# A change to a kernel

A Trainium2 kernel in raw Bass. Each change is traced through the code before it is run; then its result is given, and at the end why.

## The inputs

From the reference program:

~~~python
D_MODEL = 1024
BATCH = 1
SEQ = 512
DEPTH = 2
GRID_W = 64
CTX_LEN = 256
N_MIXERS = 2
EXPAND = 2
D_BRANCH = EXPAND * D_MODEL
FNET_GROUPS = 8
FNET_GROUP_DIM = D_BRANCH // FNET_GROUPS
RET_QK_DIM = 256
RET_HEADS = D_MODEL // RET_QK_DIM
RET_V_DIM = D_BRANCH // RET_HEADS
RET_CHUNK = 128
RET_IN_DIM = 2 * RET_HEADS * RET_QK_DIM + 2 * D_BRANCH
ROPE_BASE = 10000.0
EPS = 1e-6
N_FNET_LAYERS = (DEPTH + 1) // 2
N_RET_LAYERS = DEPTH // 2
kernel_name = 'hybrid_fnet_retention_dit_trunk'
_drawn_inputs = setup_inputs
def setup_inputs(seed: int = 0) -> dict:
    key = jax.random.key(seed)
    ks = jax.random.split(key, 16)
    f32 = jnp.float32
    nrm = lambda k, s: jax.random.normal(k, s, f32)
    return {
        'x': nrm(ks[0], (BATCH, SEQ, D_MODEL)),
        'c': nrm(ks[1], (BATCH, D_MODEL)),
        'ctx': nrm(ks[2], (BATCH, CTX_LEN, D_MODEL)),
        'c_ctx': nrm(ks[3], (D_MODEL,)),
        'norm_g': 1.0 + 0.02 * nrm(ks[4], (DEPTH, D_MODEL)),
        'ada_w': nrm(ks[5], (DEPTH, D_MODEL, 3 * D_MODEL)) * (0.5 * D_MODEL ** -0.5),
        'ada_b': 0.01 * nrm(ks[6], (DEPTH, 3 * D_MODEL)),
        'fnet_w_in': nrm(ks[7], (N_FNET_LAYERS, D_MODEL, 2 * D_BRANCH)) * D_MODEL ** -0.5,
        'fnet_w_out': nrm(ks[8], (N_FNET_LAYERS, D_BRANCH, D_MODEL)) * D_BRANCH ** -0.5,
        'ret_w_in': nrm(ks[9], (N_RET_LAYERS, D_MODEL, RET_IN_DIM)) * D_MODEL ** -0.5,
        'ret_w_out': nrm(ks[10], (N_RET_LAYERS, D_BRANCH, D_MODEL)) * D_BRANCH ** -0.5,
        'ret_decay': (-5.0 - jnp.arange(RET_HEADS, dtype=f32))[None, None, :]
                     + 0.1 * nrm(ks[11], (N_RET_LAYERS, 2, RET_HEADS)),
        'final_g': 1.0 + 0.02 * nrm(ks[12], (D_MODEL,)),
    }
def setup_inputs(seed=0):
    import zlib
    import numpy as np
    out = dict(_drawn_inputs(seed))
    spreads = {}
    factors = {'norm_g': 6.865, 'ada_b': 4.977, 'final_g': 2.888}
    for name, (base, spread) in spreads.items():
        noise = np.random.default_rng([zlib.crc32(name.encode()), seed]).standard_normal(out[name].shape)
        drawn = base * np.exp(spread * noise) if base else spread * noise
        out[name] = __import__('jax').numpy.asarray(drawn.astype(out[name].dtype))
    for name, factor in factors.items():
        out[name] = (out[name] * factor).astype(out[name].dtype)
    return out
~~~

## The kernel

This version passes the check below. Parts that the changes do not touch are left out, as marked.

~~~python
from contextlib import ExitStack
import numpy as np
import concourse.bass as bass
from concourse import mybir
F32 = mybir.dt.float32
F32R = mybir.dt.float32r
I32 = mybir.dt.int32
ALU = mybir.AluOpType
ACT = mybir.ActivationFunctionType
P = 128
D = 1024
KT = D // P
LAT, CTX = 512, 256
TOK = LAT + CTX
TT = TOK // P
DB = 2048
FT = DB // P
GROUPS, GDIM = 8, 256
HEADS, QK, DV = 4, 256, 512
# ... lines 20 to 30 left out
SLOT_Z = SLOT_U + 2 * (GROUPS - 1)
Z_PER = 6
SLOT_OUT0 = SLOT_Z + Z_PER * GROUPS
SLOT_HEAD = SLOT_OUT0 + 2 * KT
HEAD_PER = 12
SLOT_OUT1 = SLOT_HEAD + HEAD_PER * HEADS
SLOTS = SLOT_OUT1 + 2 * KT
RAW_BUFS = 3
CHUNKS = 4 + GROUPS
V_BANK = (0, 2, 3, 4, 5, 1)
POOL_TILES = 3
DONE0 = 4
SPLIT0 = 6
PHASES = {
# ... lines 45 to 51 left out
def raw_at(phase, n):
    _, bufs, first, before = PHASES[phase]
# ... lines 54 to 83 left out
def build(nc, x_lat, x_ctx, x_rows, small_in, decay_in, stream, tables_in, rope_in, out):
    ctx = ExitStack()
    with ctx:
        def sb(name, shape, dt=F32):
            return ctx.enter_context(nc.sbuf_tensor(name, shape, dt))
        def sem(name):
            return ctx.enter_context(nc.semaphore(name))
# ... lines 91 to 95 left out
        xreg = sb("xreg", [P, 2 * KT * NF])
        gate = sb("gate", [P, FT * TOK])
        raw = sb("raw", [P, RAW_BUFS, SLOT])
        small = sb("small", [P, 88])
        csf = sb("csf", [P, 2 * KT])
        mod_t = sb("mod_t", [P, 4 * CHUNKS, 4])
        mod0 = sb("mod0", [P, 16, 2])
# ... lines 103 to 108 stand in the diff
        dki = sb("dki", [P, 8], I32)
        dist = sb("dist", [P, 512 + NF])
        banks = ctx.enter_context(nc.psum_tensor("banks", [P, 8 * 512], F32))
        def bank(b, n=512, off=0, parts=P):
            return banks[0:parts, 512 * b + off:512 * b + off + n]
# ... lines 114 to 117 left out
        h_hi = hreg[:, 0:KT * TOK].rearrange("p (k t) -> p k t", k=KT)
        h_lo = hreg[:, KT * TOK:2 * KT * TOK].rearrange("p (k t) -> p k t", k=KT)
        xl, xc = xreg[:, 0:KT * LAT], xreg[:, KT * LAT:KT * TOK]
        TAIL = 8192
        sq_t = gate[:, TAIL:TAIL + 2 * TOK].rearrange("p (b n) -> p b n", b=2)
        cos_t = gate[:, TAIL + 1536:TAIL + 2048]
# ... lines 124 to 129 stand in the diff
        x3 = xl.rearrange("p (k t) -> p k t", k=KT)
        xc3 = xc.rearrange("p (k t) -> p k t", k=KT)
        x_tok = gate[:, 0:TT * D].rearrange("p (t n) -> p t n", t=TT)
        xs = [hreg[:, TT * D * i:TT * D * (i + 1)].rearrange("p (t n) -> p t n", t=TT)
              for i in range(2)]
        xf = gate[:, TT * D:2 * TT * D].rearrange("p (k n) -> p k n", k=KT)
# ... lines 136 to 142 stand in the diff
        tables = [wreg[:, TABLE_COLS * i:TABLE_COLS * (i + 1)] for i in range(2)]
        at = [0]
        def take(a, b):
            v = wreg[:, at[0]:at[0] + a * b].rearrange("p (a b) -> p a b", a=a)
# ... lines 147 to 160 left out
        tok_ss, tok_rstd = dist[:, TOK:TOK + TT], dist[:, TOK + 8:TOK + 8 + TT]
        shift0 = dist[:, TOK + 16:TOK + 32].rearrange("p (k v) -> p k v", v=2)
        q_f = gate[:, TT * D + P + 2 * TOK:TT * D + P + 2 * TOK + NF]
        def g0(kk, part):
# ... lines 165 to 171 left out
        def g1(kk, part):
# ... lines 173 to 188 left out
        g_final = small[:, 32:40]
# ... lines 190 to 193 left out
        s_x = [sem(f"x_tokens_in{i}") for i in range(TT)]
        s_raw = [sem(f"raw_in{i}") for i in range(RAW_BUFS)]
        s_xt, s_rope, s_out = sem("x_columns_in"), sem("rope_in"), sem("out_stored")
        s_xl2, s_xc2 = sem("xl_again"), sem("xc_again")
        s_row = sem("nyq_row_in")
        ones_set, ident4_set, ident_set = sem("ones_set"), sem("ident4_set"), sem("ident_set")
        eps_set = sem("eps_set")
        hi_done, split_done, slot_done = sem("hi_done"), sem("split_done"), sem("slot_done")
# ... lines 202 to 205 left out
        tok_sq, tok_root, tok_rstd_done = sem("tok_sq_done"), sem("tok_root_done"), sem("tok_rstd")
# ... lines 207 to 211 left out
        hf_hi, hf_lo = sem("h_transform_hi"), sem("h_transform_lo")
# ... lines 213 to 215 left out
        u_done, q_copied, ds_done = sem("u_done"), sem("q_copied"), sem("ds_done")
        nyq_mm, nyq_vec = sem("nyq_mm"), sem("nyq_vec")
        z_done, gated = sem("z_done"), sem("gated")
        ghi, glo = sem("g_hi_done"), sem("g_lo_done")
# ... lines 220 to 225 stand in the diff
        step, rest_done, ln_done = sem("vector_step"), sem("rest_done"), sem("ln_done")
        turned, summed = sem("turned"), sem("turn_summed")
        qkhi, qklo = sem("qk_hi_done"), sem("qk_lo_done")
        z1_done, vhi, vlo = sem("z1_done"), sem("v_hi_done"), sem("v_lo_done")
# ... lines 230 to 237 left out
        gained, out_vec, out_pool = sem("gained"), sem("out_vec"), sem("out_pool")
        block = ctx.enter_context(nc.Block())
        @block.sync
        def _(sp):
            def load(phase, n, t):
                bufs = PHASES[phase][1]
                buf = raw_at(phase, n)[0]
                sp.wait_ge(split_done, 2 * t + (2 - 2 * bufs + SPLIT0))
                sp.dma_start(raw[:, buf, :], stream[t]).then_inc(s_raw[buf], 16)
            sp.dma_start(small[:, :], small_in).then_inc(s_small, 16)
            sp.dma_start(dk[:, 0, :], decay_in.partition_broadcast(P)).then_inc(s_decay, 16)
            sp.dma_start(xreg[:, 0:FEAT_COLS], tables_in[:, 0:FEAT_COLS]).then_inc(s_feat, 16)
            for t in range(2):
                load("start", t, t)
            for t in range(TT):
# ... lines 253 to 255 left out
                sp.dma_start(x_tok[:, t, :], x_rows[t]).then_inc(s_x[t], 16)
# ... lines 257 to 264 left out
            with sp.Fori(0, KT) as j:
                for n in range(2):
                    load("out0", n, 2 * j + (SLOT_OUT0 + n))
            with sp.Fori(0, HEADS) as h:
                for n in range(HEAD_PER):
                    load("head", n, HEAD_PER * h + (SLOT_HEAD + n))
# ... lines 271 to 285 stand in the diff
            def link(instruction):
                steps[0] += 1
                instruction.then_inc(pool_step, 1)
                pool.wait_ge(pool_step, steps[0])
            def decay_first():
                d = [dk[:, i, :] for i in range(10)]
                tt = lambda o, a, b, op: link(pool.tensor_tensor(o, a, b, op))
# ... lines 293 to 309 left out
                pool.tensor_scalar(d[7], d[3], -1.0, 1.0, ALU.mult, ALU.add).then_inc(rest_done, 1)
# ... lines 311 to 329 left out
            pool.memset(ones[:, :], 1.0).then_inc(ones_set, 1)
            pool.memset(ident4[:, :], 0.0).then_inc(ident4_set, 1)
            pool.wait_ge(ident4_set, 1)
            pool.affine_select(out=ident4[:, :], in_=ident4[:, :], compare_op=ALU.not_equal,
                               fill=1.0, base=0, pattern=[[-1, 4]],
# ... lines 335 to 341 left out
            pool.wait_ge(xs_lo, TT)
            pool.dma_start(tmp_t[:, :, 0:LAT],
                           x_lat.rearrange("p (k t) -> p k t", k=KT)).then_inc(s_xt, 16)
            pool.dma_start(tmp_t[:, :, LAT:TOK],
                           x_ctx.rearrange("p (k t) -> p k t", k=KT)).then_inc(s_xt, 16)
            def nyquist_weights(g):
                pool.wait_ge(wf_lo, KT * g + KT)
                for part in range(2):
# ... lines 350 to 359 stand in the diff
            pool.wait_ge(rstd_row, 1)
            for k in range(KT):
                pool.tensor_tensor(tmp_t[:, k, :], tmp_t[:, k, :], rstd0, ALU.mult).then_inc(x_normed, 1)
                pool.wait_ge(x_normed, k + 1)
                for v, (a, b) in enumerate(((0, LAT), (LAT, TOK))):
                    pool.tensor_scalar(tmp_t[:, k, a:b], tmp_t[:, k, a:b], amul[:, 0, k, v:v + 1],
                                       mod0[:, k, v:v + 1], ALU.mult, ALU.add).then_inc(h_made, 1)
# ... lines 367 to 397 left out
            pool.wait_ge(glo, FT)
            pool.dma_start(gate[:, TAIL + 1536:TAIL + 2560], rope_in).then_inc(s_rope, 16)
            pool.wait_ge(rstd_done, 1)
# ... lines 401 to 404 left out
            pool.wait_ge(rstd_done, 2)
# ... lines 406 to 409 left out
            def norm_head(h):
                for i in range(1, 4):
# ... lines 412 to 414 left out
                    pool.tensor_tensor(head_rstd, head_rstd, p_f[:, i % 2, :],
                                       ALU.add).then_inc(oacc, 1)
# ... lines 417 to 421 left out
            def head(h, first):
                if not first:
                    norm_head(h - 1)
                def sums(n):
# ... lines 426 to 428 left out
                    pool.tensor_tensor(turn[2], turn[2], turn[3], ALU.add).then_inc(summed, 1)
                sums(0)
                if not first:
                    gate_head(h - 1)
                sums(1)
            head(0, True)
            with pool.Fori(1, HEADS) as h:
# ... lines 436 to 446 stand in the diff
                buf, landed = raw_at(phase, n)
                act.wait_ge(s_raw[buf], raw_step(phase, per) * i + landed if per else landed)
                for a in range(2):
                    c = slice(a * SLOT // 2, (a + 1) * SLOT // 2)
                    act.wait_ge(slot_done, 2 * t + (a + 1 - 4 + DONE0))
                    act.activation(ring[:, n % 2, 0, c], raw[:, buf, c], ACT.Copy).then_inc(hi_done, 1)
            def wf_hi_tiles(g, s):
                for r in range(4 * s, 4 * s + 4):
                    act.wait_ge(wf_mm, KT * g + r + 1)
                    act.activation(wf[0][:, r, :], bank(4 + r % 4, WCOLS), ACT.Copy).then_inc(wf_hi, 1)
            act.wait_ge(s_small, 16)
            act.activation(csf[:, :], small[:, 0:16], ACT.Silu).then_inc(csf_done, 1)
            act.wait_ge(s_feat, 16)
            act.activation(tables[0][:, 0:FEAT_COLS], xreg[:, 0:FEAT_COLS],
                           ACT.Copy).then_inc(tab_hi, 1)
            hi("start", 0, 0)
            hi("start", 1, 1)
            def x_root(t):
# ... lines 465 to 470 left out
                act.activation(tok_rstd[:, t:t + 1], tok_ss[:, t:t + 1], ACT.Sqrt, scale=1.0 / D,
                               bias=eps[:, :]).then_inc(tok_root, 1)
# ... lines 473 to 477 left out
            for t in range(2, TT):
                x_root(t)
                if t > 3:
                    act.wait_ge(tok_rstd_done, t)
                    act.activation(xs[0][:, t - 1, :], x_tok[:, t - 1, :], ACT.Copy,
                                   scale=tok_rstd[:, t - 1:t]).then_inc(xs_hi_act, 1)
            hi("start", 2, 2)
            hi("start", 3, 3)
            for k in range(KT):
                act.wait_ge(dft_done, k + 1)
                b = bank(2 * (k % 2) + 1)
                for dst, src, n in ((NF, 0, HALF - 2), (HALF, LAT // 2, CHALF),
                                    (NF + HALF - 2, LAT // 2 + CHALF, CHALF - 2)):
                    act.activation(xf[:, k, dst:dst + n], b[:, src:src + n],
                                   ACT.Copy).then_inc(sine_out, 1)
# ... lines 493 to 500 left out
            for k in range(KT):
                for v, kind, a, src, n in TRANSFORM_PARTS:
                    act.activation(hf[0][kind][:, k, a:a + n], xf[:, k, src:src + n], ACT.Copy,
                                   scale=amul[:, 0, k, v:v + 1]).then_inc(hf_hi, 1)
# ... lines 505 to 520 left out
            act.activation(rstd0, banks[:, 2 * 512:2 * 512 + TOK], ACT.Copy).then_inc(rstd_row, 1)
# ... lines 522 to 526 left out
            for k in range(KT):
                act.wait_ge(h_made, 2 * k + 2)
                act.activation(h_hi[:, k, :], tmp_t[:, k, :], ACT.Copy).then_inc(hhi_done, 1)
            def g_hi(kk):
                act.wait_ge(gated, 8 * (kk // 2) + 8)
                act.activation(g0(kk, 0), gate0[:, kk, :], ACT.Copy).then_inc(ghi, 1)
            def gates(jj, q, split=None, last=False):
# ... lines 534 to 544 left out
                if split is not None:
                    act.wait_ge(gated, 8 * split + 8)
                    for half in range(2):
                        act.activation(g0_hi_at(2 * split + half), one(gate0, 2 * split + half),
                                       ACT.Copy).then_inc(ghi, 1)
# ... lines 550 to 557 left out
                g_hi(kk)
            hi("out0", 2, SLOT_OUT0 + 2)
            hi("out0", 3, SLOT_OUT0 + 3)
            g_hi(14)
# ... lines 562 to 569 stand in the diff
                    act.activation(one(tmp_t[:, :, a:b], m), one(x, m), ACT.Copy,
                                   scale=one(amul[:, 1, :, v:v + 1], m)).then_inc(scaled, 1)
            act.wait_ge(mods, 2)
            act.wait_ge(glo, FT)
            x1_tile(0, 0)
            x1_tile(1, 1)
            with act.Fori(1, 3) as jj:
                for q in range(2):
                    hi("out0", 4 + 2 * q + 2 - 4, 4 * jj + (SLOT_OUT0 + 2 * q + 2), jj, 4)
                    hi("out0", 4 + 2 * q + 3 - 4, 4 * jj + (SLOT_OUT0 + 2 * q + 3), jj, 4)
                    x1_tile(2 * jj + q, q)
            hi("out0", 14, SLOT_OUT0 + 14)
# ... lines 582 to 594 stand in the diff
                else:
# ... lines 596 to 605 stand in the diff
                for i in range(4):
                    act.wait_ge(pv_done, 6 * h + 6)
                    if i == 3:
                        act.wait_ge(oacc, 3 * h + 1)
                    dst = head_rstd if i == 0 else p_f[:, i % 2, :]
                    act.activation(dst, bank(2 + i), ACT.Square).then_inc(osq, 1)
            def o_root(h):
                act.wait_ge(oss, h + 1)
                act.activation(head_rstd, bank(6), ACT.Sqrt, scale=1.0 / DV,
                               bias=eps[:, :]).then_inc(oroot, 1)
            def g1_hi(kk):
# ... lines 617 to 620 left out
                act.activation(g1(kk, 0), gate1[:, kk, :], ACT.Copy).then_inc(ghi, 1)
            def head(h, first=False, last=False):
                def used(s):
# ... lines 624 to 627 left out
                def turned_hi(n, dst):
                    for i in range(2):
                        act.wait_ge(summed, 4 * h + 2 * n + i + 1)
                        act.activation(dst[:, i, 0:LAT], turn[2 * i],
                                       ACT.Copy).then_inc(qkhi, 1)
# ... lines 633 to 645 left out
                act.activation(k_s[0][:, 0, LAT:TOK], bank(3, CTX), ACT.Copy).then_inc(qkhi, 1)
                act.activation(k_s[0][:, 1, LAT:TOK], bank(5, CTX), ACT.Copy).then_inc(qkhi, 1)
# ... lines 648 to 659 left out
                for t in range(TT):
                    act.activation(v_s[0][:, t, :], bank(V_BANK[t]), ACT.Copy).then_inc(vhi, 1)
                if last:
                    act.wait_ge(ogated, 12)
                for t in range(TT):
# ... lines 665 to 670 left out
                    act.activation(p_s[0][:, t % 2, :], p_f[:, t % 2, :],
                                   ACT.Copy).then_inc(phi, 1)
# ... lines 673 to 681 left out
            act.activation(dk[:, 1, 0:1], eps[:, :], ACT.Sqrt).then_inc(warm, 1)
# ... lines 683 to 692 left out
            def x2_sq(m, q):
                act.wait_ge(x1_done, m + (2 * KT + 1 + 4))
                act.wait_ge(acc_done, m + (2 * KT + 4))
                act.activation(sq_t[:, q, 0:LAT], one(x3, m), ACT.Square).then_inc(sq_done, 1)
            x2_sq(0, 0)
            x2_sq(1, 1)
            with act.Fori(1, 3) as jj:
                for q in range(2):
                    hi("out1", 2 * q + 2, 4 * jj + (SLOT_OUT1 + 2 * q + 2), jj, 4)
                    hi("out1", 2 * q + 3, 4 * jj + (SLOT_OUT1 + 2 * q + 3), jj, 4)
                    x2_sq(2 * jj + q, q)
            hi("out1", 14, SLOT_OUT1 + 14)
            hi("out1", 15, SLOT_OUT1 + 15)
            x2_sq(6, 0)
            for m in range(POOL_TILES):
# ... lines 708 to 717 stand in the diff
            def link(instruction):
                steps[0] += 1
                instruction.then_inc(step, 1)
                dve.wait_ge(step, steps[0])
            def lo(phase, n, t):
                buf = raw_at(phase, n)[0]
                for a in range(2):
                    c = slice(a * SLOT // 2, (a + 1) * SLOT // 2)
                    dve.wait_ge(hi_done, 2 * t + (a + 1))
                    dve.tensor_tensor(ring[:, n % 2, 1, c], raw[:, buf, c],
                                      f32(ring[:, n % 2, 0, c]), ALU.subtract).then_inc(split_done, 1)
# ... lines 729 to 737 left out
            def copy_rows(c, used):
                dve.wait_ge(slot_done, 2 * used + (2 + DONE0))
                dve.wait_ge(rows_tr, c + 1)
                dve.tensor_copy(rows, bank(7, parts=4)).then_inc(rows_done, 1)
# ... lines 742 to 751 left out
            def multiplier(layer, scale):
                g = g_norm[layer].unsqueeze(2).to_broadcast([P, KT, 2])
                link(dve.tensor_scalar(scale, scale, 1.0, 0.0, ALU.add, ALU.add))
                dve.tensor_tensor(amul[:, layer, :, :], scale, g, ALU.mult).then_inc(mods, 1)
# ... lines 756 to 758 left out
            dve.sem_inc(x1_done, 4)
            dve.sem_inc(acc_done, 3)
            dve.memset(eps[:, :], EPS).then_inc(eps_set, 1)
# ... lines 762 to 830 left out
            for k in range(KT):
                for v, kind, a, src, size in TRANSFORM_PARTS:
                    n += 1
                    dve.wait_ge(hf_hi, n)
                    dve.scalar_tensor_tensor(out=hf[1][kind][:, k, a:a + size],
# ... lines 836 to 838 left out
                                             op1=ALU.subtract).then_inc(hf_lo, 1)
# ... lines 840 to 846 left out
            def u_group(g, n, phase):
                sum_diff(g)
                wf_lo_tiles(g + 1, 0)
                lo(phase, n, 2 * g + (SLOT_U + 2))
# ... lines 851 to 858 stand in the diff
                u_group(g, 0, "u")
            u_group(GROUPS - 2, 0, "z")
            sum_diff(GROUPS - 1)
            dve.wait_ge(nyq_mm, 1)
            dve.tensor_copy(nyq_p, bank(2, NF, parts=GROUPS)).then_inc(nyq_vec, 1)
# ... lines 864 to 867 left out
            def gates(jj, q, split=None, first=False, last=False):
# ... lines 869 to 878 left out
                if split is not None:
                    for half in range(2):
                        kk = 2 * split + half
                        dve.wait_ge(ghi, kk + 1)
                        dve.tensor_tensor(g0_lo_at(kk), one(gate0, kk), f32(g0_hi_at(kk)),
                                          ALU.subtract).then_inc(glo, 1)
# ... lines 885 to 891 left out
            def g_lo(kk):
                dve.wait_ge(ghi, kk + 1)
                dve.tensor_tensor(g0(kk, 1), gate0[:, kk, :], f32(g0(kk, 0)),
                                  ALU.subtract).then_inc(glo, 1)
# ... lines 896 to 902 left out
            multiplier(1, mod1[:, 2 * KT:3 * KT, :])
            g_lo(14)
            g_lo(15)
            lo("out0", 4, SLOT_OUT0 + 4)
            lo("out0", 5, SLOT_OUT0 + 5)
            dve.wait_ge(glo, FT)
# ... lines 909 to 922 stand in the diff
                                      ALU.add).then_inc(acc_done, 1)
            for m in range(2):
                x1_tile(m, (bank(m), bank(2, CTX, CTX * m)), SLOT_OUT0 + 3)
            for m in range(2):
                x1_squares(m, m)
            with dve.Fori(1, 3) as jj:
                for q in range(2):
                    lo("out0", 2 * q + 2, 4 * jj + (SLOT_OUT0 + 2 * q + 2))
                    lo("out0", 2 * q + 3, 4 * jj + (SLOT_OUT0 + 2 * q + 3))
# ... lines 932 to 953 stand in the diff
                dve.scalar_tensor_tensor(out=h_lo[:, k, a:b], in0=tmp_t[:, k, a:b],
                                         scalar=mod1[:, 8 + k, v:v + 1], in1=f32(h_hi[:, k, a:b]),
                                         op0=ALU.add, op1=ALU.subtract).then_inc(hlo_done, 1)
# ... lines 957 to 965 stand in the diff
                h1_low(k, 1, LAT, TOK)
            def o_rstd(h):
                dve.wait_ge(oroot, h + 1)
                dve.reciprocal(head_rstd, head_rstd).then_inc(orstd, 1)
            def o_norm(h, first, end):
# ... lines 971 to 976 left out
            def last_norm():
                dve.wait_ge(orstd, HEADS)
                for i in range(4):
                    if i == 2:
                        dve.wait_ge(ogated, FT - 3)
# ... lines 982 to 985 left out
                    if i % 2:
                        dve.wait_ge(onorm, FT - 3 + i)
                        dve.tensor_tensor(gate1[:, FT - 4 + i, :], gate1[:, FT - 4 + i, :],
                                          p_f[:, 1, :], ALU.mult).then_inc(vec_gated, 1)
            def g1_lo(kk):
                dve.wait_ge(ghi, FT + kk + 1)
                dve.tensor_tensor(g1(kk, 1), gate1[:, kk, :], f32(g1(kk, 0)),
                                  ALU.subtract).then_inc(glo, 1)
            def head(h, first=False, last=False):
                lf, nlb = dk[:, 9, bass.ds(h, 1)], dk[:, 8, bass.ds(h + 4, 1)]
                def used(s):
# ... lines 997 to 1000 left out
                def turns(n, a, b):
                    for dst, src, w in ((0, a, cos_t), (1, b, sin_t), (2, a, sin_t), (3, b, cos_t)):
                        dve.tensor_tensor(turn[dst], bank(src), w, ALU.mult).then_inc(turned, 1)
                def part_lo(n, dst, src):
                    dve.wait_ge(qkhi, 6 * h + n)
                    dve.tensor_tensor(dst[1], src, f32(dst[0]), ALU.subtract).then_inc(qklo, 1)
# ... lines 1007 to 1095 left out
            dve.wait_ge(ogated, FT - 2)
            dve.wait_ge(vec_gated, 2)
            dve.memset(acc_t[:, 0:LAT], 0.0).then_inc(acc_done, 1)
            def x2_tile(m, b, used):
                dve.wait_ge(slot_done, 2 * used + (2 + DONE0))
                dve.scalar_tensor_tensor(out=one(x3, m), in0=bank(b),
                                         scalar=one(mod1[:, :, 0:1], m + 24), in1=one(x3, m),
                                         op0=ALU.mult, op1=ALU.add).then_inc(x1_done, 1)
            def x2_squares(m, q):
                dve.wait_ge(sq_done, m + (2 * KT + 1))
                dve.wait_ge(acc_done, m + (2 * KT + 5))
                dve.tensor_tensor(acc_t[:, 0:LAT], acc_t[:, 0:LAT], sq_t[:, q, 0:LAT],
                                  ALU.add).then_inc(acc_done, 1)
            for m in range(2):
                x2_tile(m, m, SLOT_OUT1 + 3)
            for m in range(2):
                x2_squares(m, m)
            with dve.Fori(1, 3) as jj:
                for q in range(2):
                    lo("out1", 2 * q + 2, 4 * jj + (SLOT_OUT1 + 2 * q + 2))
# ... lines 1116 to 1134 stand in the diff
                pe.matmul(out, left[0], right[0], start=start, stop=False)
                pe.matmul(out, left[0], right[1], start=False, stop=False)
                return pe.matmul(out, left[1], right[0], start=False, stop=stop)
            def split(t, half):
                pe.wait_ge(split_done, 2 * t + (half + 1 + SPLIT0))
            def part_of(par, col, n=P):
                return tuple(ring[:, par, part, col:col + n] for part in range(2))
            def h_part(k, a, b):
                return h_hi[:, k, a:b], h_lo[:, k, a:b]
            def project(par, t, chunks):
                for half in range(2):
# ... lines 1146 to 1149 left out
                    last.then_inc(slot_done, 1)
            def group_ends(shared, i, tile):
                return (not shared or i == 0 or tile == 0), (not shared or i == 0 or tile == 1)
            def project_pair(t, chunks, ready=None, between=None, shared=False, middle=None):
                for k in range(KT):
# ... lines 1155 to 1165 left out
                    if k % 2:
                        last.then_inc(slot_done, 1)
                    if k == KT // 2 and between is not None:
                        between()
            def both_chunks(lat, ctx_out):
                return (0, LAT, lat), (LAT, TOK, ctx_out)
            def transform_weights(g, t):
                for r in range(KT):
# ... lines 1174 to 1182 left out
                    if r % 4 == 3:
                        pe.sem_inc(slot_done, 2)
# ... lines 1185 to 1287 left out
            def out_pair(t, chunks, g, ready, between=None, shared=False):
                for kk in range(FT):
                    if kk % 2 == 0:
                        split(t + kk // 4, kk // 2 % 2)
                    pe.wait_ge(glo, ready + kk + 1)
# ... lines 1293 to 1298 left out
                    if kk % 2:
                        last.then_inc(slot_done, 1)
                    if kk == 3 and between is not None:
                        between()
            def out_tile(t, chunks, g):
                for kk in range(FT):
                    if kk % 4 == 0:
                        split(t + kk // 8, kk // 4 % 2)
                    for a, b, o in chunks:
                        last = mm3(o, part_of(kk // 8, P * (kk % 8)),
                                   (g(kk, 0)[:, a:b], g(kk, 1)[:, a:b]), kk == 0, kk == FT - 1)
                    if kk % 4 == 3:
                        last.then_inc(slot_done, 1)
            pe.wait_ge(z_done, 4 * GROUPS + 4)
            out_pair(SLOT_OUT0, [both_chunks(bank(i), bank(2, CTX, CTX * i)) for i in range(2)],
                     g0, 0, between=lambda: turn_rows(CHUNKS - 1), shared=True)
            pe.wait_ge(z_done, 4 * GROUPS + 8)
# ... lines 1316 to 1334 stand in the diff
                    project(s % 2, at(s), ((0, LAT, bank(b)),))
# ... lines 1336 to 1343 stand in the diff
                    pe.wait_ge(pf_done, 6 * h)
                    lat_pair(0, 0, 1, between=lambda: o_sum(h - 1))
                    pe.wait_ge(oroot, h)
                lat_pair(2, 7, 6)
                if first:
# ... lines 1349 to 1357 left out
                for s in range(7, 11):
                    for i in range(2):
# ... lines 1360 to 1364 left out
                        last.then_inc(slot_done, 1)
# ... lines 1366 to 1394 left out
            with pe.Fori(1, HEADS) as h:
                head(h)
            pe.wait_ge(vlo, 6 * HEADS)
            pe.wait_ge(z1_done, 4 * HEADS)
            pe.wait_ge(pf_done, 6 * HEADS)
            out_pair(SLOT_OUT1, [((0, LAT, bank(i)),) for i in range(2)], g1, FT,
                     between=lambda: o_sum(HEADS - 1))
# ... lines 1402 to 1413 stand in the diff
    return w[2 * P * k:2 * P * (k + 1), first:first + 512].reshape(2, P, 512).transpose(
        1, 0, 2).reshape(P, SLOT)
def pairs(w, rows, cols):
# ... lines 1417 to 1419 left out
def weight_stream(ada_w, fnet_in, fnet_out, ret_in, ret_out):
# ... lines 1421 to 1427 left out
    def ada(c):
        layer, first = c // 6, 512 * (c % 6)
# ... lines 1430 to 1490 left out
~~~

## The check

Each version is built for the chip and then run in the instruction-level simulator with its race detector on. The run must end, and the outputs must be finite and agree with the reference within bounds. A version can fail by a data race, a semaphore race, a deadlock, NaN or inf, wrong values, a read of memory that it has not written, or a refusal by the build. The simulator fills memory that was never written with NaN and refuses most reads of bytes that still belong to an earlier tile.

## Change 1, to the kernel above

~~~diff
--- before.py
+++ after.py
@@ -103,6 +103,7 @@
         mod1 = sb("mod1", [P, 32, 2])
         amul = sb("amul", [P, 2, KT, 2])
         ones = sb("ones", [P, P])
+        ident = sb("ident", [P, P])
         ident4 = sb("ident4", [4, 4])
         eps = sb("eps", [P, 1])
         dk = sb("dk", [P, 10, 8])
@@ -124,6 +125,8 @@
         sin_t = gate[:, TAIL + 2048:TAIL + 2560]
         acc_t = gate[:, TAIL + 2560:TAIL + 2560 + TOK]
         rstd_t = gate[:, TAIL + 3328:TAIL + 3328 + TOK]
+        spread = gate[:, 6144:6144 + TOK].rearrange("p (t n) -> p t n", t=TT)
+        tok_rms = small[:, 0:TT]
         tmp_t = gate[:, 0:KT * TOK].rearrange("p (k t) -> p k t", k=KT)
         gate0 = gate[:, :].rearrange("p (f t) -> p f t", f=FT)
         gate1 = gate[:, 0:FT * LAT].rearrange("p (f t) -> p f t", f=FT)
@@ -136,7 +139,6 @@
         squares = gate[:, TT * D:TT * D + 2 * D].rearrange("p (b n) -> p b n", b=2)
         hf = [[hreg[:, (2 * part + kind) * KT * NF:(2 * part + kind + 1) * KT * NF].rearrange(
             "p (k n) -> p k n", k=KT) for kind in range(2)] for part in range(2)]
-        ident = gate[:, TT * D:TT * D + P]
         diag = gate[:, TT * D + P:TT * D + P + TOK].rearrange("p (t n) -> p t n", t=TT)
         rstd0 = gate[:, TT * D + P + TOK:TT * D + P + 2 * TOK]
         y3 = xreg[:, :].rearrange("p (g n) -> p g n", g=GROUPS)
@@ -220,6 +222,9 @@
         x1_done, sq_done, acc_done = sem("x1_done"), sem("sq_done"), sem("acc_done")
         scaled, sum_sq_done = sem("x_scaled"), sem("sum_sq_done")
         root_done, rstd_done = sem("root_done"), sem("rstd_done")
+        spread_done, rows_spread = sem("spread_done"), sem("rows_spread")
+        last_lat, last_half = sem("last_tile_lat"), sem("last_tile_half")
+        x2_half, sq_half, acc_half = sem("x2_half"), sem("sq_half"), sem("acc_half")
         t_vec, t_pool = sem("t_vec"), sem("t_pool")
         vec_gated = sem("o_gated_by_vector")
         warm, pool_step = sem("root_table_loaded"), sem("gpsimd_step")
@@ -271,15 +276,13 @@
             with sp.Fori(0, KT) as j:
                 for n in range(2):
                     load("out1", n, 2 * j + (SLOT_OUT1 + n))
-            for m in range(KT):
-                if m < POOL_TILES:
-                    sp.wait_ge(out_pool, m + 1)
-                    src = tmp_t[:, m, 0:LAT]
-                else:
-                    sp.wait_ge(out_vec, m - POOL_TILES + 1)
-                    src = x3[:, m, :]
-                sp.dma_start(out[m], src).then_inc(s_out, 16)
-            sp.wait_ge(s_out, 16 * KT)
+            for h in range(2):
+                c = slice(LAT // 2 * h, LAT // 2 * (h + 1))
+                for a, b in ((POOL_TILES, 6), (6, KT)):
+                    sp.wait_ge(out_vec, (KT - POOL_TILES) * h + b - POOL_TILES)
+                    sp.dma_start(out[a:b].rearrange("m p t -> p m t")[:, :, c],
+                                 x3[:, a:b, c]).then_inc(s_out, 16)
+            sp.wait_ge(s_out, 16 * 6)
         @block.gpsimd
         def _(pool):
             steps = [0]
@@ -350,10 +353,9 @@
                     pool.tensor_copy(nyq_w[part][:, :, g:g + 1],
                                      f32(wf[part][:, :, GDIM:GDIM + 1])).then_inc(nyq_copied, 1)
             nyquist_weights(0)
-            pool.wait_ge(hf_lo, KT + 1)
-            pool.memset(ident, 0.0).then_inc(ident_set, 1)
+            pool.memset(ident[:, :], 0.0).then_inc(ident_set, 1)
             pool.wait_ge(ident_set, 1)
-            pool.affine_select(out=ident, in_=ident, compare_op=ALU.not_equal, fill=1.0, base=0,
+            pool.affine_select(out=ident[:, :], in_=ident[:, :], compare_op=ALU.not_equal, fill=1.0, base=0,
                                pattern=[[-1, P]], channel_multiplier=1).then_inc(ident_set, 1)
             decay_second()
             pool.wait_ge(s_xt, 32)
@@ -436,11 +438,13 @@
                 head(h, False)
             norm_head(HEADS - 1)
             gate_head(HEADS - 1, (0, 2))
-            pool.wait_ge(rstd_done, 3)
-            for m in range(POOL_TILES):
-                pool.wait_ge(gained, m + 1)
-                pool.tensor_tensor(tmp_t[:, m, 0:LAT], tmp_t[:, m, 0:LAT], rstd_t[:, 0:LAT],
-                                   ALU.mult).then_inc(out_pool, 1)
+            for h in range(2):
+                c = slice(LAT // 2 * h, LAT // 2 * (h + 1))
+                pool.wait_ge(rstd_done, 3 + h)
+                for m in range(POOL_TILES):
+                    pool.wait_ge(gained, m + 1)
+                    pool.tensor_tensor(tmp_t[:, m, c], tmp_t[:, m, c], rstd_t[:, c],
+                                       ALU.mult).then_inc(out_pool, 1)
         @block.scalar
         def _(act):
             def hi(phase, n, t, i=0, per=0):
@@ -562,8 +566,16 @@
             g_hi(15)
             hi("out0", 4, SLOT_OUT0 + 4)
             hi("out0", 5, SLOT_OUT0 + 5)
-            def x1_tile(m, q):
-                for v, (a, b, x) in enumerate(((0, LAT, x3), (LAT, TOK, xc3))):
+            def root(n, first, tiles):
+                act.wait_ge(sum_sq_done, n + 1)
+                act.activation(tok_rms[:, first:first + tiles], bank(4, tiles, first), ACT.Sqrt,
+                               scale=1.0 / D, bias=eps[:, :]).then_inc(root_done, 1)
+            def rstd_copy(n, a, b, src):
+                act.wait_ge(rows_spread, n + 2)
+                act.activation(rstd_t[:, a:b], src, ACT.Copy).then_inc(rstd_done, 1)
+            def x1_tile(m, q, parts=(0, 1)):
+                for v in parts:
+                    a, b, x = ((0, LAT, x3), (LAT, TOK, xc3))[v]
                     act.wait_ge(x1_done, 2 * m + (v + 1 + 4))
                     act.wait_ge(acc_done, 2 * m + (v + 1))
                     act.activation(sq_t[:, q, a:b], one(x, m), ACT.Square).then_inc(sq_done, 1)
@@ -582,13 +594,11 @@
             hi("out0", 15, SLOT_OUT0 + 15)
             x1_tile(6, 0)
             act.activation(dk[:, 1, 0:1], eps[:, :], ACT.Sqrt).then_inc(warm, 1)
+            x1_tile(7, 1, (0,))
+            root(0, 0, 4)
+            x1_tile(7, 1, (1,))
             hi("head", 0, SLOT_HEAD)
             hi("head", 1, SLOT_HEAD + 1)
-            x1_tile(7, 1)
-            def root(n, a, b):
-                act.wait_ge(sum_sq_done, n + 1)
-                act.activation(rstd_t[:, a:b], banks[:, a:b], ACT.Sqrt, scale=1.0 / D,
-                               bias=eps[:, :]).then_inc(root_done, 1)
             def h1_hi(k, v, a, b):
                 if v == 0 and k not in (2, 5):
                     act.wait_ge(t_vec, [0, 1, 3, 4, 6, 7].index(k) + 1)
@@ -596,10 +606,12 @@
                     act.wait_ge(t_pool, (2, 5).index(k) + 1 if v == 0 else k + 3)
                 act.activation(h_hi[:, k, a:b], tmp_t[:, k, a:b], ACT.Identity,
                                bias=mod1[:, 8 + k, v:v + 1]).then_inc(hhi_done, 1)
-            root(0, 0, LAT)
-            root(1, LAT, TOK)
+            rstd_copy(0, 0, LAT, bank(7))
             for k in range(KT):
                 h1_hi(k, 0, 0, LAT)
+                if k == 4:
+                    root(1, 4, 2)
+            rstd_copy(1, LAT, TOK, bank(3, CTX))
             for k in range(KT):
                 h1_hi(k, 1, LAT, TOK)
             def o_squares(h):
@@ -708,10 +720,21 @@
                 act.activation(tmp_t[:, m, 0:LAT], x3[:, m, :], ACT.Copy,
                                scale=g_final[:, m:m + 1]).then_inc(gained, 1)
             act.activation(dk[:, 1, 0:1], eps[:, :], ACT.Sqrt).then_inc(warm, 1)
-            x2_sq(7, 1)
-            act.wait_ge(sum_sq_done, 3)
-            act.activation(rstd_t[:, 0:LAT], bank(0), ACT.Sqrt, scale=1.0 / D,
-                           bias=eps[:, :]).then_inc(root_done, 1)
+            act.wait_ge(acc_done, 7 + (2 * KT + 4))
+            for h in range(2):
+                c = slice(LAT // 2 * h, LAT // 2 * (h + 1))
+                act.wait_ge(x2_half, h + 1)
+                act.activation(sq_t[:, 1, c], x3[:, KT - 1, c], ACT.Square).then_inc(sq_half, 1)
+                act.wait_ge(sum_sq_done, 3 + h)
+                act.activation(tok_rms[:, 2 * h:2 * h + 2], bank(0, 2, 2 * h), ACT.Sqrt, scale=1.0 / D,
+                               bias=eps[:, :]).then_inc(root_done, 1)
+                act.wait_ge(rows_spread, 5 + 2 * h)
+                act.activation(rstd_t[:, c], bank(3 + 2 * h, LAT // 2), ACT.Copy).then_inc(rstd_done, 1)
+            for h in range(2):
+                c = slice(LAT // 2 * h, LAT // 2 * (h + 1))
+                act.wait_ge(out_pool, POOL_TILES * (h + 1))
+                act.dma_start(out[0:POOL_TILES].rearrange("m p t -> p m t")[:, :, c],
+                              tmp_t[:, 0:POOL_TILES, c]).then_inc(s_out, 16)
         @block.vector
         def _(dve):
             steps = [0]
@@ -851,8 +874,9 @@
                 wf_lo_tiles(g + 1, 1)
                 lo(phase, n + 1, 2 * g + (SLOT_U + 3))
             dve.wait_ge(ident_set, 2)
+            dve.wait_ge(hf_lo, 12)
             for t in range(TT):
-                dve.tensor_scalar(diag[:, t, :], ident, tok_rstd[:, t:t + 1], None,
+                dve.tensor_scalar(diag[:, t, :], ident[:, :], tok_rstd[:, t:t + 1], None,
                                   ALU.mult).then_inc(diag_done, 1)
             u_group(0, 0, "u")
             with dve.Fori(1, GROUPS - 2) as g:
@@ -909,14 +933,17 @@
             dve.memset(acc_t, 0.0).then_inc(acc_done, 1)
             dve.wait_ge(s_xl2, 16)
             dve.wait_ge(s_xc2, 16)
-            def x1_tile(m, banks_lc, used):
-                dve.wait_ge(slot_done, 2 * used + (2 + DONE0))
-                for v, x in enumerate((x3, xc3)):
+            def x1_tile(m, banks_lc, used, parts=(0, 1)):
+                if used is not None:
+                    dve.wait_ge(slot_done, 2 * used + (2 + DONE0))
+                for v in parts:
+                    x = (x3, xc3)[v]
                     dve.scalar_tensor_tensor(out=one(x, m), in0=banks_lc[v],
                                              scalar=one(mod1[:, :, v:v + 1], m), in1=one(x, m),
                                              op0=ALU.mult, op1=ALU.add).then_inc(x1_done, 1)
-            def x1_squares(m, q):
-                for v, (a, b) in enumerate(((0, LAT), (LAT, TOK))):
+            def x1_squares(m, q, parts=(0, 1)):
+                for v in parts:
+                    a, b = ((0, LAT), (LAT, TOK))[v]
                     dve.wait_ge(sq_done, 2 * m + (v + 1))
                     dve.wait_ge(acc_done, 2 * m + (v + 3))
                     dve.tensor_tensor(acc_t[:, a:b], acc_t[:, a:b], sq_t[:, q, a:b],
@@ -932,22 +959,34 @@
                     x1_tile(2 * jj + q, (bank(3 + 2 * q), bank(4 + 2 * q, CTX)),
                             4 * jj + (SLOT_OUT0 + 2 * q + 1))
                     x1_squares(2 * jj + q, q)
-            for q in range(2):
-                if q == 0:
-                    lo("out0", 14, SLOT_OUT0 + 14)
-                    lo("out0", 15, SLOT_OUT0 + 15)
-                else:
-                    lo("head", 0, SLOT_HEAD)
-                x1_tile(6 + q, (bank(3 + 2 * q), bank(4 + 2 * q, CTX)), SLOT_OUT0 + 13 + 2 * q)
-                x1_squares(6 + q, q)
+            lo("out0", 14, SLOT_OUT0 + 14)
+            lo("out0", 15, SLOT_OUT0 + 15)
+            x1_tile(6, (bank(3), bank(4, CTX)), SLOT_OUT0 + 13)
+            x1_squares(6, 0)
+            def token_rstd(n, first, tiles):
+                dve.wait_ge(root_done, n + 1)
+                r = tok_rms[:, first:first + tiles]
+                link(dve.reciprocal(r, r))
+                dve.tensor_tensor(spread[:, first:first + tiles, :],
+                                  ident[:, :].unsqueeze(1).to_broadcast([P, tiles, P]),
+                                  r.unsqueeze(2).to_broadcast([P, tiles, P]),
+                                  ALU.mult).then_inc(spread_done, 1)
+            last_banks = bank(5), bank(6, CTX)
+            dve.wait_ge(last_lat, 1)
+            x1_tile(7, last_banks, None, (0,))
+            x1_squares(7, 1, (0,))
+            dve.wait_ge(glo, FT)
+            dve.wait_ge(ident_set, 2)
+            token_rstd(0, 0, 4)
+            x1_tile(7, last_banks, SLOT_OUT0 + 15, (1,))
+            x1_squares(7, 1, (1,))
+            lo("head", 0, SLOT_HEAD)
             lo("head", 1, SLOT_HEAD + 1)
-            dve.wait_ge(root_done, 1)
-            dve.reciprocal(rstd_t[:, 0:LAT], rstd_t[:, 0:LAT]).then_inc(rstd_done, 1)
-            dve.wait_ge(rstd_done, 1)
+            dve.wait_ge(rows_spread, 1)
             def h1_norm(k):
                 if k < KT and k not in (2, 5):
                     dve.wait_ge(scaled, 2 * k + 1)
-                    dve.tensor_tensor(tmp_t[:, k, 0:LAT], tmp_t[:, k, 0:LAT], rstd_t[:, 0:LAT],
+                    dve.tensor_tensor(tmp_t[:, k, 0:LAT], tmp_t[:, k, 0:LAT], bank(2),
                                       ALU.mult).then_inc(t_vec, 1)
             def h1_low(k, v, a, b):
                 dve.wait_ge(hhi_done, KT * (v + 1) + k + 1)
@@ -957,9 +996,8 @@
             h1_norm(0)
             h1_norm(1)
             for k in range(KT):
-                if k == 1:
-                    dve.wait_ge(root_done, 2)
-                    dve.reciprocal(rstd_t[:, LAT:TOK], rstd_t[:, LAT:TOK]).then_inc(rstd_done, 1)
+                if k == 5:
+                    token_rstd(1, 4, 2)
                 h1_norm(k + 2)
                 h1_low(k, 0, 0, LAT)
             for k in range(KT):
@@ -1116,19 +1154,33 @@
                     lo("out1", 2 * q + 3, 4 * jj + (SLOT_OUT1 + 2 * q + 3))
                     x2_tile(2 * jj + q, 7 - q, 4 * jj + (SLOT_OUT1 + 2 * q + 1))
                     x2_squares(2 * jj + q, q)
-            for q in range(2):
-                if q == 0:
-                    lo("out1", 14, SLOT_OUT1 + 14)
-                    lo("out1", 15, SLOT_OUT1 + 15)
-                x2_tile(6 + q, 7 - q, SLOT_OUT1 + 13 + 2 * q)
-                x2_squares(6 + q, q)
-            dve.wait_ge(root_done, 3)
-            dve.reciprocal(rstd_t[:, 0:LAT], rstd_t[:, 0:LAT]).then_inc(rstd_done, 1)
-            dve.wait_ge(rstd_done, 3)
-            for m in range(POOL_TILES, KT):
-                dve.scalar_tensor_tensor(out=x3[:, m, :], in0=x3[:, m, :], scalar=g_final[:, m:m + 1],
-                                         in1=rstd_t[:, 0:LAT], op0=ALU.mult,
-                                         op1=ALU.mult).then_inc(out_vec, 1)
+            lo("out1", 14, SLOT_OUT1 + 14)
+            lo("out1", 15, SLOT_OUT1 + 15)
+            x2_tile(6, 7, SLOT_OUT1 + 13)
+            x2_squares(6, 0)
+            def last_out(h):
+                c = slice(LAT // 2 * h, LAT // 2 * (h + 1))
+                dve.wait_ge(rows_spread, 4 + 2 * h)
+                for m in range(POOL_TILES, KT):
+                    dve.scalar_tensor_tensor(out=x3[:, m, c], in0=x3[:, m, c],
+                                             scalar=g_final[:, m:m + 1], in1=bank(1 + h, LAT // 2),
+                                             op0=ALU.mult, op1=ALU.mult).then_inc(out_vec, 1)
+            for h in range(2):
+                c = slice(LAT // 2 * h, LAT // 2 * (h + 1))
+                if h == 0:
+                    dve.wait_ge(last_half, 1)
+                else:
+                    dve.wait_ge(slot_done, 2 * SLOTS + DONE0)
+                dve.scalar_tensor_tensor(out=x3[:, KT - 1, c], in0=bank((6, 4)[h], LAT // 2),
+                                         scalar=mod1[:, 24 + KT - 1, 0:1], in1=x3[:, KT - 1, c],
+                                         op0=ALU.mult, op1=ALU.add).then_inc(x2_half, 1)
+                dve.wait_ge(sq_half, h + 1)
+                dve.wait_ge(acc_done, KT - 1 + (2 * KT + 5))
+                dve.tensor_tensor(acc_t[:, c], acc_t[:, c], sq_t[:, 1, c], ALU.add).then_inc(acc_half, 1)
+                if h == 0:
+                    dve.wait_ge(glo, 2 * FT)
+                token_rstd(2 + h, 2 * h, 2)
+                last_out(h)
         @block.tensor
         def _(pe):
             def mm3(out, left, right, start, stop):
@@ -1316,19 +1368,52 @@
             pe.wait_ge(mod_copied, CHUNKS + 1)
             for q in range(2):
                 out_tile(SLOT_OUT0 + 4 + 2 * q, both_chunks(bank(3 + 2 * q), bank(4 + 2 * q, CTX)), g0)
-            with pe.Fori(2, 4) as jj:
+            with pe.Fori(2, 3) as jj:
                 for q in range(2):
                     pe.wait_ge(x1_done, 4 * jj + (2 * q + 2))
                     out_tile(4 * jj + (SLOT_OUT0 + 2 * q),
                              both_chunks(bank(3 + 2 * q), bank(4 + 2 * q, CTX)), g0)
-            pe.wait_ge(acc_done, 2 * KT + 3)
-            pe.matmul(bank(0), ones[:, :], acc_t[:, 0:LAT], start=True, stop=True).then_inc(sum_sq_done, 1)
-            pe.wait_ge(acc_done, 2 * KT + 4)
-            pe.matmul(bank(1, CTX), ones[:, :], acc_t[:, LAT:TOK], start=True,
-                      stop=True).then_inc(sum_sq_done, 1)
+            pe.wait_ge(x1_done, 14)
+            out_tile(SLOT_OUT0 + 12, both_chunks(bank(3), bank(4, CTX)), g0)
+            pe.wait_ge(x1_done, 16)
+            def out_last(t, chunks, g, arrived, between):
+                for n, (a, b, o) in enumerate(chunks):
+                    for kk in range(FT):
+                        if n == 0 and kk % 4 == 0:
+                            split(t + kk // 8, kk // 4 % 2)
+                        last = mm3(o, part_of(kk // 8, P * (kk % 8)), (g(kk, 0)[:, a:b], g(kk, 1)[:, a:b]),
+                                   kk == 0, kk == FT - 1)
+                        if n == 1 and kk % 4 == 3:
+                            last.then_inc(slot_done, 1)
+                        if n == 1:
+                            between(kk)
+                    if n == 0:
+                        last.then_inc(arrived, 1)
+            def token_sums(first, tiles, out):
+                for t in range(first, first + tiles):
+                    last = pe.matmul(out[:, t:t + 1], acc_t[:, P * t:P * t + P], ones[:, 0:1],
+                                     start=True, stop=True)
+                last.then_inc(sum_sq_done, 1)
+            def token_rows(n, first, tiles, outs):
+                pe.wait_ge(spread_done, n + 1)
+                for out in outs:
+                    for t in range(tiles):
+                        last = pe.matmul(out[:, P * t:P * t + P], ones[:, :], spread[:, first + t, :],
+                                         start=True, stop=True)
+                    last.then_inc(rows_spread, 1)
+            def lat_sums(kk):
+                if kk == 9:
+                    pe.wait_ge(acc_done, 2 * KT + 3)
+                    pe.wait_ge(x1_done, 18)
+                    token_sums(0, 4, bank(4))
+            out_last(SLOT_OUT0 + 14, both_chunks(bank(5), bank(6, CTX)), g0, last_lat, lat_sums)
+            token_rows(0, 0, 4, (bank(2), bank(7)))
             def o_sum(h):
                 pe.wait_ge(oacc, 3 * h + 3)
                 pe.matmul(bank(6), ones[:, :], head_rstd, start=True, stop=True).then_inc(oss, 1)
+            def ctx_sums():
+                pe.wait_ge(acc_done, 2 * KT + 4)
+                token_sums(4, 2, bank(4))
             def head(h, first=False):
                 at = lambda s: HEAD_PER * h + (SLOT_HEAD + s)
                 def lat(s, b):
@@ -1336,8 +1421,9 @@
                 def lat_pair(s, b0, b1, ready=None, between=None):
                     project_pair(at(s), [((0, LAT, bank(b0)),), ((0, LAT, bank(b1)),)], ready, between)
                 if first:
-                    pe.wait_ge(root_done, 2)
-                    lat_pair(0, 0, 1, KT)
+                    lat_pair(0, 0, 1, KT, between=ctx_sums)
+                    token_rows(1, 4, 2, (bank(3),))
+                    pe.wait_ge(rstd_done, 1)
                 else:
                     pe.wait_ge(vlo, 6 * h)
                     pe.wait_ge(z1_done, 4 * h)
@@ -1402,12 +1488,24 @@
             pe.wait_ge(oroot, HEADS)
             for q in range(2):
                 out_tile(SLOT_OUT1 + 4 + 2 * q, ((0, LAT, bank(7 - q)),), g1)
-            with pe.Fori(2, 4) as jj:
+            with pe.Fori(2, 3) as jj:
                 for q in range(2):
                     pe.wait_ge(x1_done, 2 * jj + (q + 2 * KT + 3))
                     out_tile(4 * jj + (SLOT_OUT1 + 2 * q), ((0, LAT, bank(7 - q)),), g1)
-            pe.wait_ge(acc_done, 3 * KT + 5)
-            pe.matmul(bank(0), ones[:, :], acc_t[:, 0:LAT], start=True, stop=True).then_inc(sum_sq_done, 1)
+            pe.wait_ge(x1_done, 2 * 3 + (2 * KT + 3))
+            out_tile(SLOT_OUT1 + 12, ((0, LAT, bank(7)),), g1)
+            pe.wait_ge(x1_done, 2 * 3 + (1 + 2 * KT + 3))
+            def half_sums(kk):
+                if kk == 8:
+                    pe.wait_ge(acc_half, 1)
+                    token_sums(0, 2, bank(0))
+                if kk == 14:
+                    token_rows(2, 0, 2, (bank(1), bank(3)))
+            out_last(SLOT_OUT1 + 14, ((0, LAT // 2, bank(6, LAT // 2)),
+                                      (LAT // 2, LAT, bank(4, LAT // 2))), g1, last_half, half_sums)
+            pe.wait_ge(acc_half, 2)
+            token_sums(2, 2, bank(0))
+            token_rows(3, 2, 2, (bank(2), bank(5)))
 def mtile(w, cols):
     return w[:, cols].reshape(KT, P, P).transpose(1, 0, 2).reshape(P, SLOT)
 def wide(w, first, k):
~~~

### Trace

1. Hunks in order.
- `ident` becomes its own [P,P] tensor (512 bytes per partition).
- `spread` = gate columns 6144..6912; `tok_rms` = `small[:, 0:6]`; the old `ident` view goes.
- Eight semaphores are added.
- SP stores x3 in four DMAs; the `s_out` total is 16*6.
- Pool drops its `hf_lo` wait before `ident`; its last multiply runs by halves.
- ACT gets `root`, `rstd_copy`, a split `x1_tile`, a halved ending and two stores.
- DVE gets `hf_lo` 12, a split `x1_tile`, `token_rstd`, norms reading bank 2, and a halved ending.
- PE gets `out_last`, `token_sums`, `token_rows` and `ctx_sums`, on banks 0 to 7.

2. Space and old aliases. The total cannot be formed, since the `hreg`, `wreg` and `ring` sizes are left out; growth is 512 bytes. `diag` (6272..7040) lies over `xf` tiles 0 and 1. DVE now waits `hf_lo` 12. The `TRANSFORM_PARTS` count is left out, but with up to six parts per tile 12 covers DVE's own reads of tiles 0 and 1, and each instruction of its hf_lo loop waited for its `hf_hi`, which covers ACT's reads. `ident_set` 2 orders the new tensor. Closed on printed lines, given that count.

3. Does `spread` hit live data? `tmp_t` ends at 6144 and TAIL starts at 8192. In layer 0 the columns are `gate0[:, 8]`; `dve.wait_ge(glo, FT)` follows the hi and lo reads. In layer 1 they are gate1 tiles 12 and 13; `dve.wait_ge(glo, 2 * FT)` = 32 covers 16 + 16. `tok_rms` covers inputs of the first Silu, which ACT itself read at the start. No other printed line reads them.

4. Layer 0 output, PE. `Fori(2,3)` does m=4,5. Tile 6 waits `x1_done` 14 = 4 + 2*5 (m=4 has left banks 3, 4). Tile 7 waits 16 (m=5 has left 5, 6). Pass n=0 fills bank 5 and increments `last_lat`; n=1 fills bank 6 and gives four `slot_done` increments, as two slots need. DVE reads bank 5 while PE writes bank 6, so there is no bank conflict.

5. At kk=9, `token_sums(0, 4, bank(4))` waits `acc_done` 19 and `x1_done` 18. The accumulator count is 3 + 1 (memset) + 14 + 1 = 19 after m=7's latent square. `x1_done` 18 = 4 + 14 means DVE has read m=6's context from bank 4. Can PE wait for ever there? DVE needs `last_lat` (already given) and `sq_done` 15; ACT gives that after `x1_done` 19, before `root(0)`. No step needs n=1 to finish. Both ring slots were split before `x1_tile(6)`. Closed.

6. Arithmetic. The output column is acc.T @ ones, one sum per token on partitions. Sqrt(sum/D + eps) and the linked reciprocal give r. `spread` = ident*r, and ones.T @ spread repeats r[n] on all partitions. The values equal the former ones. Each column is a complete start/stop matmul. The Trainium skill on PSUM says `first_mm` clears written bits over the bank, not data, so columns 0..3 survive each other, as they do `ctx_sums` at columns 4..5. No accumulation is open in banks 4, 0, 1 or 3 when they are written this way.

7. Counter `rows_spread`: bank 2 →1, bank 7 →2, bank 3 →3, then banks 1, 3 →4, 5 and banks 2, 5 →6, 7. DVE waits 1, 4, 6; ACT waits n+2 = 2, 3, then 5, 7. Banks agree. `spread_done` 1..4 against n+1, `root_done` 1..4, `sum_sq_done` 1..4 and `rstd_done` 1..4 agree too, and each has one incrementing engine.

8. Is there a cycle around the context statistics? DVE stops at k=5 for `root_done` 2, having issued norms 0..6 (without 2, 5) and lows 0..4. ACT runs `root(1)` after h1_hi(4) and waits `sum_sq_done` 2. PE runs `ctx_sums` after k=4 of the first pair. The exact ready lines are left out, but `ready` is indexed per k and `between` sits at k == KT//2, so PE needs low 4 at most, which is issued. Its `acc_done` 20 comes before `rows_spread` 1 on DVE. Tiles 2 and 5 need pool, which needs `rstd_done` 1, given by ACT before h1_hi(0). No cycle. Had DVE stopped at k=4, low 4 would be missing.

9. Bank 4 again: does PE overwrite columns while ACT reads 0..3? PE waited `spread_done` 1, which follows `root_done` 1. Bank 7: `pe.wait_ge(rstd_done, 1)` precedes `lat_pair(2, 7, 6)`. Bank 6's context was read by DVE before `acc_done` 20. Bank 2 is read by DVE norms up to k=7, before low 7, on which the first pair depends. Bank 3 is read by `rstd_copy(1)`; the next PE write to it is in left-out lines. The printed user is the context key, `bank(3, CTX)`, and its input needs pool's scaling after `rstd_done` 2. No unordered write is shown, though this is the least visible place.

10. Layer 1 ending. Tile 6 waits `x1_done` 25 = 20 + 5 (m=4, bank 7); tile 7 waits 26 (m=5, bank 6). Half 0 goes to bank 6, half 1 to bank 4. ACT's `acc_done` 27 = 21 + 6 frees `sq_t[:, 1]` from m=5; DVE's 28 covers m=6. At kk=8 PE waits `acc_half` 1, which DVE reaches from `last_half`, `x2_half` and `sq_half`. At kk=14 it waits `spread_done` 3, which needs `root_done` 3 from the kk=8 sums. DVE then waits `rows_spread` 4, given by PE at kk=14, and only afterwards `2 * SLOTS + DONE0`. No cycle. Columns 2, 3 of bank 0 are written after `acc_half` 2, which DVE issues after `root_done` 3. Banks 2, 3 and 5 held head data and bank 1 an earlier tile's; PE has since waited all 16 gate parts through `glo`, and for bank 1 the `x1_done` counts of the later tiles.

11. x3 half 0 of tile 7 is overwritten after `sq_half` 1; half 1 uses other columns. Pool multiplies by `rstd_t[:, c]` while ACT writes the other half. No surviving printed wait needs the dropped m=7 counts (`x1_done` 28, `acc_done` 29).

12. Stores. `out_vec` thresholds are 3, 5, 8, 10 against increments of 5 per half. ACT waits `out_pool` 3, then 6. Six DMAs give 96, and only the full total is waited, which the Trainium skill on DMA says means all data landed. ACT may issue HWDGE copies. SBUF sides keep partitions in dim 0.

13. Operand rules. `h1_norm` and `last_out` each take one PSUM input. The last `x1`/`x2` updates take one PSUM tensor too. `token_rstd` has two SBUF inputs starting at partition 0. `link` orders the reciprocal before its read. Pool touches no PSUM. Nothing is refused on what is shown.

14. Weighing. No fault was found. The riskiest new access is the bank 4 sums inside the tile-7 pass, closed by `pe.wait_ge(x1_done, 18)` and, for its second use, by `pe.wait_ge(spread_done, n + 1)`. The remaining doubt is the reuse of bank 3 in the left-out head lines, together with the unseen space total. The forecast is a pass.

Verdict before the run: it passes the check (chance of passing: 80 in 100).

### Result

The version passed the check. It also gave the right result on a Trainium2 chip.

## Why change 1 passed

A near version failed with a data race:

~~~text
PsumBankConflict: PSUM bank conflict (core 0): DVE READ(banks) and the earlier Activation READ(banks) both use PSUM bank 2, partitions 0-31, and nothing orders them: the earlier instruction is Activation instruction #433 and engine DVE is only synchronized with Activation instructions through #432.
Prior Instruction I-1997 : ACT Activation wait:S[rows_spread]>=1 out=[dt.float32@gate_set+11520:[[12288, 128], [1, 512]]] in=[dt.float32@banks_set+1024:[[4096, 128], [1, 512]], 0, 1, 0] func=ActivationFunctionType.Copy  update:S[rstd_done]++1
[cut]
~~~

From that version to this one (the hunks that bear on the fault; 3 others are left out):

~~~diff
--- before.py
+++ after.py
@@ -572,5 +572,5 @@
                                scale=1.0 / D, bias=eps[:, :]).then_inc(root_done, 1)
             def rstd_copy(n, a, b, src):
-                act.wait_ge(rows_spread, n + 1)
+                act.wait_ge(rows_spread, n + 2)
                 act.activation(rstd_t[:, a:b], src, ACT.Copy).then_inc(rstd_done, 1)
             def x1_tile(m, q, parts=(0, 1)):
@@ -607,5 +607,5 @@
                 act.activation(h_hi[:, k, a:b], tmp_t[:, k, a:b], ACT.Identity,
                                bias=mod1[:, 8 + k, v:v + 1]).then_inc(hhi_done, 1)
-            rstd_copy(0, 0, LAT, bank(2))
+            rstd_copy(0, 0, LAT, bank(7))
             for k in range(KT):
                 h1_hi(k, 0, 0, LAT)
@@ -1395,10 +1395,11 @@
                                      start=True, stop=True)
                 last.then_inc(sum_sq_done, 1)
-            def token_rows(n, first, tiles, out):
+            def token_rows(n, first, tiles, outs):
                 pe.wait_ge(spread_done, n + 1)
-                for t in range(tiles):
-                    last = pe.matmul(out[:, P * t:P * t + P], ones[:, :], spread[:, first + t, :],
-                                     start=True, stop=True)
-                last.then_inc(rows_spread, 1)
+                for out in outs:
+                    for t in range(tiles):
+                        last = pe.matmul(out[:, P * t:P * t + P], ones[:, :], spread[:, first + t, :],
+                                         start=True, stop=True)
+                    last.then_inc(rows_spread, 1)
             def lat_sums(kk):
                 if kk == 9:
@@ -1407,5 +1408,5 @@
                     token_sums(0, 4, bank(4))
             out_last(SLOT_OUT0 + 14, both_chunks(bank(5), bank(6, CTX)), g0, last_lat, lat_sums)
-            token_rows(0, 0, 4, bank(2))
+            token_rows(0, 0, 4, (bank(2), bank(7)))
             def o_sum(h):
                 pe.wait_ge(oacc, 3 * h + 3)
@@ -1422,5 +1423,6 @@
                 if first:
                     lat_pair(0, 0, 1, KT, between=ctx_sums)
-                    token_rows(1, 4, 2, bank(3))
+                    token_rows(1, 4, 2, (bank(3),))
+                    pe.wait_ge(rstd_done, 1)
                 else:
                     pe.wait_ge(vlo, 6 * h)
~~~

The riskiest place is the layer 0 broadcast of 1/rms: two engines need it at about the same time, with nothing ordering one read against the other. `token_rows(0, 0, 4, (bank(2), bank(7)))` writes it twice. DVE's `h1_norm` reads `bank(2)`, while ACT's `rstd_copy(0, 0, LAT, bank(7))` reads the other copy. `outs` increments `rows_spread` once per bank, so DVE's wait for 1 covers bank 2 and ACT's `n + 2` = 2 covers bank 7. `pe.wait_ge(rstd_done, 1)` keeps `lat_pair(2, 7, 6)` from overwriting bank 7 during the copy.

The near version read bank 2 from both engines, each after `rows_spread` 1. The message's ACT instruction writes `gate_set+11520` (8192 + 3328, `rstd_t`) from `banks_set+1024` (bank 2). The DVE read is likely the first `h1_norm`, because the message does not name its instruction. Both accesses are reads, and sharing a producer's semaphore does not order the readers.

The message states the rule, and the PSUM skill page agrees: two engines on one bank and quadrant collide, reads against reads included, and readers mostly get wrong data. On a chip the near version's overlap is not run.

The trace in hindsight. The forecast was right. Step 7 comes nearest: it pairs bank 2 with `rows_spread` 1 and bank 7 with 2, and recounts correctly. On the banks it says only "Banks agree", though, and never says why two copies exist; step 14 instead ranks bank 4 riskiest. So the read-against-read risk was passed over rather than closed.

Step 9 is false in "The printed user is the context key": `bank(V_BANK[t])` with `V_BANK[2]` = 3 and `bank(2 + i)` with i = 1 also read bank 3. Its claim that the key's input needs `rstd_done` 2 rested on left-out Pool lines. Step 1 miscounts the new semaphores: the diff adds seven (`spread_done`, `rows_spread`, `last_lat`, `last_half`, `x2_half`, `sq_half`, `acc_half`), not eight, and no later step uses that number. Step 8 rests on left-out `ready` lines. The pass settles the space and bank 3 doubts for the checker.

To carry over. When a change makes two engines consume one fresh PSUM result, check that their reads are ordered or use different banks, because two unordered reads of one bank and quadrant already conflict. If copies are made per reader, recount the shared semaphore for each copy.
